# A change to a kernel

A Trainium2 kernel in Tile. Each change is traced through the code before it is run; then its result is given, and at the end why.

## The inputs

From the reference program:

~~~python
D_MODEL = 1024
BATCH = 1
SEQ = 1024
DEPTH = 1
DEC_BATCH = 8
DEC_SEQ = 16
PAST_LEN = 512
CHUNK = 64
EPS = 1e-6
A_CHUNK = 128
A_GROUPS = 8
A_WIDTH = D_MODEL
A_GDIM = A_WIDTH // A_GROUPS
B_HEADS = 4
B_DK = 256
B_DV = 512
B_QK = B_HEADS * B_DK
B_V = B_HEADS * B_DV
ROPE_BASE = 10000.0
SPLITS = (A_WIDTH, 2 * A_WIDTH, 2 * A_WIDTH + B_QK, 2 * A_WIDTH + 2 * B_QK,
          2 * A_WIDTH + 2 * B_QK + B_V, 2 * A_WIDTH + 2 * B_QK + 2 * B_V)
IN_COLS = 2 * A_WIDTH + 2 * B_QK + 2 * B_V + 2 * D_MODEL
P_HEADS = 8
P_NKEYS = 128
P_EXPERTS = P_NKEYS * P_NKEYS
P_DKEY = 256
P_HALF = P_DKEY // 2
P_TOPK = 16
P_BLOCK = 256
kernel_name = "hybrid_sgu_retention_peer_stream_step"
_drawn_inputs = setup_inputs
def setup_inputs(seed: int = 0) -> dict:
    key = jax.random.key(seed)
    ks = jax.random.split(key, 21)
    f = jnp.float32
    nrm = lambda k, shape, scale: jax.random.normal(k, shape, f) * scale
    return {
        "x_prompt": nrm(ks[0], (BATCH, SEQ, D_MODEL), 1.0),
        "x_sample": nrm(ks[1], (DEC_BATCH, DEC_SEQ, D_MODEL), 1.0),
        "state_ret": nrm(ks[2], (DEPTH, DEC_BATCH, B_HEADS, B_DK, B_DV), 0.1),
        "w_in": nrm(ks[3], (DEPTH, D_MODEL, IN_COLS), D_MODEL ** -0.5),
        "w_s": nrm(ks[4], (DEPTH, A_GROUPS, A_CHUNK, A_CHUNK), A_CHUNK ** -0.5),
        "b_s": 1.0 + nrm(ks[5], (DEPTH, A_GROUPS, A_CHUNK), 0.02),
        "g_sgu": 1.0 + nrm(ks[6], (DEPTH, A_WIDTH), 0.02),
        "w_proj_a": nrm(ks[7], (DEPTH, A_WIDTH, D_MODEL), A_WIDTH ** -0.5),
        "w_proj_b": nrm(ks[8], (DEPTH, B_V, D_MODEL), B_V ** -0.5),
        "b_gate": nrm(ks[9], (DEPTH, 2 * D_MODEL), 0.01),
        "w_out": nrm(ks[10], (DEPTH, D_MODEL, D_MODEL), D_MODEL ** -0.5),
        "g_mix": 1.0 + nrm(ks[11], (DEPTH, D_MODEL), 0.02),
        "g_ffn": 1.0 + nrm(ks[12], (DEPTH, D_MODEL), 0.02),
        "w_query": nrm(ks[13], (DEPTH, D_MODEL, P_HEADS * P_DKEY), D_MODEL ** -0.5),
        "sub_keys_1": nrm(ks[14], (DEPTH, P_NKEYS, P_HALF), P_HALF ** -0.5),
        "sub_keys_2": nrm(ks[15], (DEPTH, P_NKEYS, P_HALF), P_HALF ** -0.5),
        "expert_u": nrm(ks[16], (DEPTH, P_EXPERTS, D_MODEL), D_MODEL ** -0.5),
        "expert_v": nrm(ks[17], (DEPTH, P_EXPERTS, D_MODEL), D_MODEL ** -0.5),
        "g_final": 1.0 + nrm(ks[18], (D_MODEL,), 0.02),
    }
def setup_inputs(seed=0):
    import zlib
    import numpy as np
    out = dict(_drawn_inputs(seed))
    spreads = {}
    factors = {'b_s': 8.0,
     'g_sgu': 2.759,
     'b_gate': 8.0,
     'g_ffn': 8.0,
     'w_query': 4.169,
     'sub_keys_1': 4.204,
     'sub_keys_2': 4.248,
     'expert_u': 4.605,
     'expert_v': 4.128,
     'g_final': 2.899}
    for name, (base, spread) in spreads.items():
        noise = np.random.default_rng([zlib.crc32(name.encode()), seed]).standard_normal(out[name].shape)
        drawn = base * np.exp(spread * noise) if base else spread * noise
        out[name] = __import__('jax').numpy.asarray(drawn.astype(out[name].dtype))
    for name, factor in factors.items():
        out[name] = (out[name] * factor).astype(out[name].dtype)
    return out
~~~

## The kernel

This version passes the check below. Parts that the changes do not touch are left out, as marked.

~~~python
from contextlib import ExitStack
import concourse.bass as bass
import concourse.tile as tile
from concourse import mybir
from concourse._compat import with_exitstack
F32 = mybir.dt.float32
F32R = mybir.dt.float32r
BF16 = mybir.dt.bfloat16
I32 = mybir.dt.int32
U32 = mybir.dt.uint32
AF = mybir.ActivationFunctionType
OP = mybir.AluOpType
AX = mybir.AxisListType
P = 128
D = 1024
KD = D // P
NTILE = 9
HEADS, DK, DV = 4, 256, 512
PH, NKEYS, TOPK = 8, 128, 16
HK = PH * TOPK
NB, LS = 8, 16
PAST = 512
EPS = 1e-6
GAMMA = [1.0 - 2.0 ** (-5.0 - h) for h in range(HEADS)]
U_IN, U_PA, U_PB, U_OUT, U_Q, N_UNITS = 0, 80, 88, 104, 112, 128
C_GMIX, C_GSGU, C_BG, C_SK1, C_SK2 = 0, 8, 16, 32, 160
N_VEC = 288
K_KDP, K_EPP, K_DMP, K_TRI, K_IOTA, K_ID = 0, 4, 8, 520, 648, 776
N_CST = 904
S_KDS, S_EPS, S_DMS, S_TRS = 0, 32, 36, 548
N_SMP = 676
GROUPS = [[0], [1, 2, 3, 4], [5, 6, 7, 8]]
JOBS = [("g", 0), ("p", 1), ("g", 2), ("p", 3), ("g", 4), ("p", 7), ("p", 8), ("g", 5), ("g", 6)]
DENSE = [t for kind, t in JOBS if kind == "p"]
TD = len(DENSE) * P
LT = 16
BE = 4
@with_exitstack
def step_kernel(ctx: ExitStack, tc: tile.TileContext, x, state, wall, wst, bs, rows, vec, cst, smp, cosd, sind, euv,
                eud, evd,
                y_p, y_s, st_p, st_s, sgu_s):
    nc = tc.nc
    ctx.enter_context(tc.manual_schedule())
    const = ctx.enter_context(tc.tile_pool(name="const", bufs=1))
    dr = ctx.enter_context(tc.tile_pool(name="dr", bufs=1, space=bass.MemoryType.DRAM))
    peer = ctx.enter_context(tc.tile_pool(name="peer", bufs=1))
    wp = ctx.enter_context(tc.tile_pool(name="wp", bufs=2))
    trunk_sb, trunk_ps = ExitStack(), ExitStack()
    act = trunk_sb.enter_context(tc.tile_pool(name="act", bufs=1))
    gp = trunk_ps.enter_context(tc.tile_pool(name="gp", bufs=2, space=bass.MemoryType.PSUM))
    sp = trunk_ps.enter_context(tc.tile_pool(name="sp", bufs=4, space=bass.MemoryType.PSUM))
    mm, tr = nc.tensor.matmul, nc.tensor.transpose
    cs = const.tile([P, N_CST], F32, name="cs")
    nc.sync.dma_start(cs, cst)
    vc = const.tile([P, N_VEC], F32, name="vc")
    nc.sync.dma_start(vc, vec)
    ident = cs[:, K_ID:K_ID + P]
    sk = [vc[:, C_SK1:C_SK1 + P], vc[:, C_SK2:C_SK2 + P]]
    hb = const.tile([P, 16], F32, name="hb")
    nc.vector.tensor_scalar(hb, vc[:, C_BG:C_BG + 16], 0.5, None, op0=OP.mult)
    epst = const.tile([P, 1], F32, name="epst")
    nc.vector.memset(epst, EPS)
    gfin = const.tile([P, D], F32, name="gfin")
    nc.sync.dma_start(gfin, row_bcast(rows, 2))
    xsp, tsp, ssp = [], [], []
    for i in range(NTILE):
        xsp.append(dr.tile([P, D], F32, name=f"xsp{i}"))
        tsp.append(dr.tile([P, D], F32, name=f"tsp{i}"))
        ssp.append(dr.tile([P, PH, 2 * P], F32, name=f"ssp{i}"))
    pdr = dr.tile([TD // LT, P, NKEYS * LT], F32, name="pdr")
    iota = const.tile([P, TOPK], BF16, name="iota")
    nc.vector.tensor_copy(iota, cs[:, K_IOTA:K_IOTA + TOPK])
    stsp = [dr.tile([P, 2, DV], F32, name=f"stsp{h}") for h in range(HEADS)]
    order = []
    for g in range(len(GROUPS)):
        for h in range(HEADS):
            for b in (8 + h, 12 + h, 16 + 2 * h, 17 + 2 * h, 24 + 2 * h, 25 + 2 * h):
                order += [U_IN + 2 * b, U_IN + 2 * b + 1]
# ... lines 79 to 86 left out
        order += [U_OUT + i for i in range(8)] + [U_Q + i for i in range(16)]
    per = len(order) // len(GROUPS)
    whole = lambda n: len(GROUPS[n // per]) == 1
    NRAW, NPART, NBK = 2, 3, 3
    wst_ = {"take": 0, "load": 0, "split": 0}
    raws, parts = {}, {}
    def load(n):
        u, whole_tag = order[n], ("wraw", "whi", "wlo")[n % 3]
        t = wp.tile([P, 4, 256], F32, name="wraw", **({"tag": whole_tag} if whole(n) else {}),
                    bufs=NPART if whole(n) and n % 3 else NRAW)
        nc.sync.dma_start(t, wall[u])
        return t
    def take():
        n = wst_["take"]
        wst_["take"] += 1
        while wst_["split"] < min(n + 2, len(order)):
# ... lines 103 to 110 left out
            else:
                hi = wp.tile([P, 4, 256], F32R, name="whi", bufs=NPART)
                lo = wp.tile([P, 4, 256], F32R, name="wlo", bufs=NPART)
# ... lines 114 to 118 left out
    def products(w, a):
        return [(w[0], a[0])] if len(a) == 1 else [(w[0], a[0]), (w[1], a[0]), (w[0], a[1])]
    late = []
    def store(out, src, after=2):
        late.append([after, out, src])
    def flush(all_=False):
        for e in late:
            e[0] -= 1
        while late and (all_ or late[0][0] <= 0):
            _, out, src = late.pop(0)
            nc.sync.dma_start(out, src)
    def mm_us(n, parts=3):
        return n / 2400.0 * (4 if parts == 1 else 1)
    def gemm_f(acts, T, base, nk=2):
        ps = gp.tile([P, 2, 512], F32, name="gps")
# ... lines 134 to 144 left out
    def gemm_t(acts, nt, base):
        ps = gp.tile([P, 4, 256], F32, name="gps")
# ... lines 147 to 157 left out
        return ps[:, :nt]
    def split(parts, src, scale=None):
        if scale is None:
            nc.scalar.copy(parts[0], src)
        else:
            nc.scalar.activation(parts[0], src, AF.Copy, scale=scale)
        if len(parts) == 1:
            return
        if scale is None:
            nc.vector.tensor_tensor(parts[1], src, parts[0].bitcast(F32), op=OP.subtract)
        else:
            nc.vector.scalar_tensor_tensor(parts[1], src, scale, parts[0].bitcast(F32), op0=OP.mult, op1=OP.subtract)
    def sumsq(src, dst):
        junk = gp.tile([P, D], F32, name="gps")
        nc.scalar.activation(junk, src, AF.Square, accum_out=dst)
    def rstd_of(r, ssq, n, bias):
        nc.scalar.activation(r, ssq, AF.Sqrt, scale=1.0 / n, bias=bias)
        nc.vector.reciprocal(r, r)
    def pair_tiles(pool, T, tag, k=KD):
        return [pool.tile([P, k, T], F32R if T > P else F32, name=f"{tag}{j}", tag=f"{tag}{j}")
                for j in range(2 if T > P else 1)]
    def trunk(gi):
        tl = GROUPS[gi]
        nt = len(tl)
        T = nt * P
        sample = tl[0] == 0
        hT = pair_tiles(act, T, "h")
        with tc.tile_pool(name="p0", bufs=1) as pl:
            xt = pl.tile([P, nt, D], F32, name="xt")
            ss = pl.tile([P, 4], F32, name="ss")
# ... lines 188 to 193 left out
            for k in range(KD):
                ps = sp.tile([P, 512], F32, name="sps")
# ... lines 196 to 199 left out
        with tc.tile_pool(name="pm", bufs=1) as pm:
            pb = pm.tile([P, KD, T], F32, name="pb")
            with tc.tile_pool(name="p1", bufs=1) as pl:
                yield from retention(pl, tl, nt, T, sample, hT, pb)
            with tc.tile_pool(name="p2", bufs=1) as pl:
# ... lines 205 to 208 left out
        with tc.tile_pool(name="p3", bufs=1) as py:
            tT = pair_tiles(py, T, "y")
            with tc.tile_pool(name="p4", bufs=1) as pl:
                yield from project(pl, tl, nt, T, mT, tT)
                flush(True)
            with tc.tile_pool(name="p5", bufs=1) as pl:
                yield from query(pl, tl, nt, T, tT)
                flush(True)
    def retention(pl, tl, nt, T, sample, hT, pb):
        cosT = pl.tile([P, T], F32, name="cosT")
        sinT = pl.tile([P, T], F32, name="sinT")
        nc.sync.dma_start(cosT, cosd[:, tl[0] * P:tl[0] * P + T])
        nc.sync.dma_start(sinT, sind[:, tl[0] * P:tl[0] * P + T])
        cos2 = cosT[:, None, :].to_broadcast([P, 2, T])
        sin2 = sinT[:, None, :].to_broadcast([P, 2, T])
        if sample:
            cm = pl.tile([P, S_TRS], F32, name="cm")
            nc.sync.dma_start(cm, smp[:, :S_TRS])
            qm = pl.tile([P, 2, NB, 2 * LS], F32, name="qm")
            nc.vector.memset(qm, 0.0)
        def rotary(ps, name):
            a = pl.tile([P, 2, T], F32, name=name)
            b = pl.tile([P, 2, T], F32, name="rot", tag="sg")
            nc.vector.tensor_tensor(a, ps, cos2, op=OP.mult)
            nc.vector.tensor_tensor(b, ps, sin2, op=OP.mult)
            nc.vector.tensor_tensor(a[:, 0], a[:, 0], b[:, 1], op=OP.subtract)
            nc.vector.tensor_tensor(a[:, 1], a[:, 1], b[:, 0], op=OP.add)
            return a
        def finish(o):
            ybT = pair_tiles(pl, T, "y", 4)
            for i in range(nt):
                ps = sp.tile([P, 4, P], F32, name="sps")
                for k in range(4):
                    tr(ps[:, k], o[:, i, k * P:(k + 1) * P], ident)
                split([t[:, :, i * P:(i + 1) * P] for t in ybT], ps)
            return ybT
        def merge_b(ybT, h):
            for cb in range(4):
                dst = pb[:, 2 * cb:2 * cb + 2]
                if h == HEADS - 1:
                    th = pl.tile([P, 2, T], F32, name="th", tag="sg")
# ... lines 250 to 261 left out
        for h in range(HEADS):
# ... lines 263 to 267 left out
            v = pl.tile([P, nt, DV], F32, name="v")
# ... lines 269 to 271 left out
            sc = pl.tile([P, nt, P], F32, name="sc")
            kt = pl.tile([P, nt, 256], F32, name="kt")
            for i, t in enumerate(tl):
                cols = slice(i * P, (i + 1) * P)
                ps = sp.tile([P, 512], F32, name="sps")
# ... lines 277 to 282 left out
                if t == 0:
                    nc.scalar.copy(kt[:, i], ps[:, P:3 * P])
                    for c in range(2):
                        qv = q[:, c, cols].rearrange("p (b a l) -> p b a l", a=2, l=LS)
                        dv = qm[:, c].rearrange("p (b a) m -> p b a m", a=2)
                        for a in range(2):
                            nc.vector.tensor_copy(dv[:, :, a, a * LS:(a + 1) * LS], qv[:, :, a])
                else:
                    nc.scalar.activation(kt[:, i], ps[:, P:3 * P], AF.Copy, scale=cs[:, K_KDP + h:K_KDP + h + 1])
                yield 0.6
            ss = pl.tile([P, 4], F32, name="ss", bufs=2)
            S = None
            if tl[0] > 1:
                S = pl.tile([P, 2, DV], F32, name="S")
                nc.sync.dma_start(S, stsp[h])
            for i, t in enumerate(tl):
                cols = slice(i * P, (i + 1) * P)
                po = sp.tile([P, DV], F32, name="sps")
                if t == 0:
                    mm(po, sc[:, i], v[:, i], start=True, stop=False)
                    for b in range(NB):
                        c0 = S_KDS + h * NB + b
                        for c in range(2):
                            Sb = pl.tile([P, DV], F32, name="Sb", bufs=6)
                            nc.sync.dma_start(Sb, state[b, h, c * P:(c + 1) * P])
                            kb = pl.tile([P, P], F32, name="kb", bufs=2)
                            nc.scalar.activation(kb, kt[:, i, c * P:(c + 1) * P], AF.Copy, scale=cm[:, c0:c0 + 1])
                            pu = sp.tile([P, DV], F32, name="sps")
                            mm(pu, kb, v[:, i], start=True, stop=True)
                            r = 2 * LS * (b // 2)
                            mm(po[r:r + 2 * LS], qm[:, c, b], Sb, start=False, stop=b % 2 == 1 and c == 1)
                            nc.vector.scalar_tensor_tensor(Sb, Sb, GAMMA[h] ** LS, pu, op0=OP.mult, op1=OP.add)
                            store(st_s[b, h, c * P:(c + 1) * P], Sb, 1)
                        yield 3.5
                else:
                    mm(po, sc[:, i], v[:, i], start=True, stop=S is None)
                    pus = []
                    for c in range(2):
                        pu = sp.tile([P, DV], F32, name="sps")
                        mm(pu, kt[:, i, c * P:(c + 1) * P], v[:, i], start=True, stop=True)
                        pus.append(pu)
                    if S is not None:
                        for c in range(2):
                            mm(po, q[:, c, cols], S[:, c], start=False, stop=c == 1)
                        for c in range(2):
                            nc.vector.scalar_tensor_tensor(S[:, c], S[:, c], GAMMA[h] ** P, pus[c],
                                                           op0=OP.mult, op1=OP.add)
                    else:
                        S = pl.tile([P, 2, DV], F32, name="S")
# ... lines 332 to 340 left out
            rr = pl.tile([P, 4], F32, name="rr", bufs=2)
            ep, e = (cm, S_EPS + h) if sample else (cs, K_EPP + h)
            rstd_of(rr[:, :nt], ss[:, :nt], DV, ep[:, e:e + 1])
            for j in range(2):
                ps = yield from gemm_t(hT, nt, U_IN + 2 * (24 + 2 * h + j))
                sg = pl.tile([P, nt, 256], F32, name="sg", tag="sg")
# ... lines 347 to 354 left out
    def gating(pl, tl, nt, T, sample, hT, pb):
        va = pl.tile([P, nt, D], F32, name="va")
        wsb = {}
        if sample:
            trs = pl.tile([P, P], F32, name="trs")
            nc.sync.dma_start(trs, smp[:, S_TRS:S_TRS + P])
            w16 = pl.tile([P, 8, LS], F32, name="w16")
            for n in range(NB):
                nc.sync.dma_start(w16[n * LS:(n + 1) * LS], wst[:, :LS, :LS].rearrange("g m n -> m g n"))
        def prefetch_ws(g):
            if g < 8:
                bsb = pl.tile([P, P], F32, name="bsb", bufs=2)
                nc.sync.dma_start(bsb, row_bcast(bs, slice(g, g + 1)))
                ws = pl.tile([P, P], F32, name="ws", bufs=2)
                if sample:
                    r16 = lambda a: a.rearrange("p (b l) -> p b l", l=LS)
                    nc.vector.tensor_tensor(r16(ws), r16(trs), w16[:, g, None, :].to_broadcast([P, NB, LS]), op=OP.mult)
                else:
                    nc.sync.dma_start(ws, wst[g])
                    nc.vector.tensor_tensor(ws, ws, cs[:, K_TRI:K_TRI + P], op=OP.mult)
                wsb[g] = ws, bsb
# ... lines 376 to 380 left out
        ss = pl.tile([P, 4], F32, name="ss")
# ... lines 382 to 385 left out
        if sample:
            for j in range(2):
                cols = slice(j * 512, (j + 1) * 512)
                grow = pl.tile([P, 512], F32, name="grow", bufs=2)
# ... lines 390 to 393 left out
        for b in range(4):
            ups = yield from gemm_f(hT, T, U_IN + 2 * b)
            for c in range(2):
                g = 2 * b + c
                uT = pl.tile([P, T], F32, name="uT", bufs=2)
# ... lines 399 to 401 left out
                ps = sp.tile([P, 512], F32, name="sps")
                for i, t in enumerate(tl):
                    mm(ps[:, i * P:(i + 1) * P], va[:, i, g * P:(g + 1) * P], ws, start=True, stop=True)
                yt = pl.tile([P, T], F32, name="yt")
# ... lines 406 to 413 left out
        for cb in range(4):
            ps = yield from gemm_f(hT, T, U_IN + 2 * (32 + cb))
            th = []
            for c in range(2):
                j = 2 * cb + c
                th.append(pl.tile([P, T], F32, name="th", tag="uT", bufs=2))
# ... lines 420 to 425 left out
    def project(pl, tl, nt, T, mT, tT):
        grow = pl.tile([P, D], F32, name="grow")
        nc.sync.dma_start(grow, row_bcast(rows, 1))
        x1 = pl.tile([P, nt, D], F32, name="x1")
# ... lines 430 to 435 left out
        ss = pl.tile([P, 4], F32, name="ss")
        for i, t in enumerate(tl):
            sumsq(x1[:, i], ss[:, i:i + 1])
            rstd_of(ss[:, i:i + 1], ss[:, i:i + 1], D, epst)
            tt = pl.tile([P, D], F32, name="tt", bufs=2)
            nc.vector.scalar_tensor_tensor(tt, x1[:, i], ss[:, i:i + 1], grow, op0=OP.mult, op1=OP.mult)
            store(xsp[t], x1[:, i])
            store(tsp[t], tt, 1)
            for j in range(2):
                ps = sp.tile([P, 4, P], F32, name="sps")
# ... lines 446 to 449 left out
    def query(pl, tl, nt, T, tT):
        def scores(h, qh):
            for i, t in enumerate(tl):
                ps = sp.tile([P, 2, P], F32, name="sps")
                for c in range(2):
                    mm(ps[:, c], qh[:, c, i * P:(i + 1) * P], sk[c], start=True, stop=True)
                st = pl.tile([P, 2, P], F32, name="st", bufs=2 * nt)
                nc.scalar.copy(st, ps)
                store(ssp[t][:, h], st.rearrange("p a b -> p (a b)"), 1)
        prev = None
        for h in range(PH):
            qh = pl.tile([P, 2, T], F32, name="qh", bufs=2)
            nc.scalar.copy(qh, (yield from gemm_f(tT, T, U_Q + 2 * h)))
            if prev:
                scores(*prev)
# ... lines 465 to 468 left out
    GB, AHEAD, LAG = 4, 2, 1
    PACE = [4.2]
    ready = set()
    T_ = {}
    def topk_units(kind, t):
        d = T_[t] = {}
        if kind == "g":
            d["x"] = peer.tile([P, D], F32, name="tx", bufs=2)
            nc.sync.dma_start(d["x"], tsp[t])
            d["acc"] = peer.tile([P, D], F32, name="acc", bufs=2)
            nc.sync.dma_start(d["acc"], xsp[t])
            d["idx"] = peer.tile([P, HK], I32, name="idx", bufs=2)
            d["s"] = peer.tile([P, HK], F32, name="sdot", bufs=2)
        d["w"] = peer.tile([P, HK], F32, name="w", bufs=2)
        v12 = peer.tile([P, 2, PH, TOPK], F32, name="v12")
        i12 = peer.tile([P, 2, PH, TOPK], BF16, name="i12")
        tmp = peer.tile([P, P], F32, name="ktmp")
        sc = {}
        def load_s(h):
            if h < PH:
                sc[h] = peer.tile([P, 2 * P], F32, name="s12", bufs=2)
                nc.sync.dma_start(sc[h], ssp[t][:, h])
        def top16(src, tmp, v, ix):
            nc.vector.max(v[:, :8], src)
            nc.vector.max_index(ix[:, :8], v[:, :8], src)
            nc.vector.match_replace(tmp, v[:, :8], src, -3.0e38)
            nc.vector.max(v[:, 8:], tmp)
            nc.vector.max_index(ix[:, 8:], v[:, 8:], tmp)
        load_s(0)
        load_s(1)
        for h in range(PH):
            iu = peer.tile([P, 2, TOPK], U32, name="iu")
            for c in range(2):
                top16(sc[h][:, c * P:(c + 1) * P], tmp, v12[:, c, h], iu[:, c])
            nc.vector.tensor_copy(i12[:, :, h], iu)
            load_s(h + 2)
            yield 2.5
        cand = peer.tile([P, PH, 64], F32, name="cand", tag="oh")
        lo = 0
        for i0, i1, nj in ((0, 1, 16), (1, 4, 8), (4, 8, 4), (8, 16, 1)):
            ni = i1 - i0
            nc.vector.tensor_tensor(cand[:, :, lo:lo + ni * nj].rearrange("p h (i j) -> p h i j", j=nj),
                                    v12[:, 0, :, i0:i1, None].to_broadcast([P, PH, ni, nj]),
                                    v12[:, 1, :, None, :nj].to_broadcast([P, PH, ni, nj]), op=OP.add)
            lo += ni * nj
        vals = peer.tile([P, PH, TOPK], F32, name="vals")
        pos = peer.tile([P, PH, TOPK], U32, name="pos")
        for h in range(PH):
            top16(cand[:, h], tmp[:, :64], vals[:, h], pos[:, h])
# ... lines 518 to 521 left out
        pf, fi = (peer.tile([P, HK], F32, name=n) for n in ("pf", "fi"))
        sh = peer.tile([P, HK], U32, name="sh")
        ij = peer.tile([P, 2, HK], BF16, name="ij")
        ts, stt, tt = nc.vector.tensor_scalar, nc.vector.scalar_tensor_tensor, nc.vector.tensor_tensor
        nc.vector.tensor_copy(pf, pos)
        ts(sh, pos, 3, None, op0=OP.logical_shift_right)
        ts(fi, sh, -1.0, 0.0, op0=OP.add, op1=OP.max)
        ts(sh, pos, 2, None, op0=OP.logical_shift_right)
        stt(fi, sh, -6.0, fi, op0=OP.add, op1=OP.max)
        stt(fi, pf, -48.0, fi, op0=OP.add, op1=OP.max)
        nc.vector.tensor_copy(ij[:, 0], fi)
        tt(pf, pf, fi, op=OP.subtract)
        m = peer.tile([P, HK], F32, name="m", tag="sh")
        for lim, mul, out in ((8.0, 3.0, pf), (4.0, 4.0, pf), (1.0, 8.0, ij[:, 1])):
            ts(m, fi, lim, mul, op0=OP.min, op1=OP.mult)
            tt(out, pf, m, op=OP.subtract)
        yield 2.0
        e = d["e"] = peer.tile([P, 2, HK], F32, name="e12")
        for c in range(2):
            for q in range(2):
                n, hh = HK // 2, PH // 2
                hs = slice(q * n, (q + 1) * n)
                oh = peer.tile([P, n, TOPK], BF16, name="oh")
# ... lines 545 to 550 left out
        if kind == "g":
            stt(m, e[:, 0], float(NKEYS), e[:, 1], op0=OP.mult, op1=OP.add)
            nc.vector.tensor_copy(d["idx"], m)
        w3 = d["w"].rearrange("p (h k) -> p h k", k=TOPK)
        sm = peer.tile([P, PH], F32, name="sm")
        tt(w3, vals, vals[:, :, 0:1].to_broadcast([P, PH, TOPK]), op=OP.subtract)
        nc.scalar.activation(d["w"], d["w"], AF.Exp)
        nc.vector.tensor_reduce(sm, w3, axis=AX.X, op=OP.add)
        nc.vector.reciprocal(sm, sm)
        tt(w3, w3, sm[:, :, None].to_broadcast([P, PH, TOPK]), op=OP.mult)
        yield 1.0
    queue = []
    def dots(t, j, b):
        d = T_[t]
        nc.vector.tensor_tensor_reduce(out=b[:, :D], in0=b[:, :D], in1=d["x"], op0=OP.mult, op1=OP.add,
                                       scale=1.0, scalar=0.0, accum_out=d["s"][:, j:j + 1])
        nc.scalar.activation(d["s"][:, j:j + 1], d["s"][:, j:j + 1], AF.Gelu_apprx_tanh)
        nc.scalar.activation(d["s"][:, j:j + 1], d["s"][:, j:j + 1], AF.Copy, scale=d["w"][:, j:j + 1])
    def gathered(n_left):
        if len(queue) > AHEAD and queue[AHEAD] is not None:
            dots(*queue[AHEAD])
        if len(queue) > AHEAD + LAG:
            last = queue.pop()
            if last is not None:
                t, j, b = last
                d = T_[t]
                nc.vector.scalar_tensor_tensor(d["acc"], b[:, D:], d["s"][:, j:j + 1], d["acc"], op0=OP.mult, op1=OP.add)
                if j == HK - 1:
                    out_norm(d["acc"], d["x"], t)
                    del T_[t]
    def gather(t):
        d = T_[t]
        for j in range(HK):
            b = peer.tile([P, 2 * D], F32, name="gat", bufs=GB)
            nc.gpsimd.indirect_dma_start(out=b, out_offset=None, in_=euv,
                                         in_offset=bass.IndirectOffsetOnAxis(ap=d["idx"][:, j:j + 1], axis=0))
            queue.insert(0, (t, j, b))
            gathered(1)
            yield PACE[0]
    def drain():
        for _ in range(AHEAD + LAG + 1):
            queue.insert(0, None)
            gathered(0)
        queue.clear()
    def expand(t):
        d = T_.pop(t)
        ps = sp.tile([P, 3, P], F32, name="sps")
        tr(ps[:, 0], d["e"][:, 0], ident)
        tr(ps[:, 1], d["e"][:, 1], ident)
        tr(ps[:, 2], d["w"], ident)
        eT = peer.tile([P, 3, P], F32, name="eT")
        nc.scalar.copy(eT, ps)
        io = cs[:, K_IOTA:K_IOTA + P]
        st = None
        def products(c, ab):
            nonlocal st
            if c % 2 == 0:
                st = peer.tile([P, NKEYS, LT], F32, name="gat", bufs=GB)
            for q in range(2):
                ps = sp.tile([P, 4, P], F32, name="sps")
                for j in range(4):
                    mm(ps[:, j], ab[:, 0, 4 * q + j], ab[:, 1, 4 * q + j], start=True, stop=True)
                k = 8 * (c % 2) + 4 * q
                nc.scalar.copy(st[:, :, k:k + 4].rearrange("p e t -> p t e"), ps)
            if c % 2:
                nc.gpsimd.dma_start(pdr[DENSE.index(t) * (P // LT) + c // 2], st.rearrange("p e t -> p (e t)"))
        last = None
        for c in range(2 * P // LT):
            ab = peer.tile([P, 2, 8, P], F32, name="gat", bufs=GB)
            nc.vector.tensor_tensor(ab[:, 1], eT[:, 1, 8 * c:8 * c + 8, None].to_broadcast([P, 8, P]),
                                    io[:, None, :].to_broadcast([P, 8, P]), op=OP.is_equal)
            for j in range(8):
                k = 8 * c + j
                nc.vector.tensor_scalar(ab[:, 0, j], io, eT[:, 0, k:k + 1], eT[:, 2, k:k + 1],
                                        op0=OP.is_equal, op1=OP.mult)
            if last:
                products(*last)
            last = c, ab
            yield 4.0
        products(*last)
    def out_norm(acc, junk, t):
        r = peer.tile([P, 1], F32, name="rfin")
        nc.scalar.activation(junk, acc, AF.Square, accum_out=r)
        rstd_of(r, r, D, epst)
        nc.vector.scalar_tensor_tensor(acc, acc, r, gfin, op0=OP.mult, op1=OP.mult)
        nc.sync.dma_start(y_s if t == 0 else y_p[t - 1], acc)
    expanded = set()
    def jobs():
        pre = None
        for n, (kind, t) in enumerate(JOBS):
            if pre is None:
                while t not in ready:
                    yield None
                pre = topk_units(kind, t)
            for c in pre:
                yield c
            pre = None
            i = 0
            nxt = JOBS[n + 1] if n + 1 < len(JOBS) else (None, None)
            for c in (gather if kind == "g" else expand)(t):
                yield c
                i += 1
                if nxt[1] in ready and i % (4 if kind == "g" else 1) == 0:
                    if pre is None:
                        pre = topk_units(*nxt)
                    next(pre, None)
            if kind == "p":
                expanded.add(t)
            elif nxt[0] != "g":
                drain()
    side = jobs()
    tm = ts = 0.0
    def run_side(limit):
        nonlocal ts
        while ts < limit:
            try:
                c = next(side)
            except StopIteration:
                return
            if c is None:
                ts = limit
                return
            ts += c
    def advance(c):
        nonlocal tm
        tm += c
        flush()
        run_side(tm)
    for gi in range(len(GROUPS)):
        for c in trunk(gi):
            advance(c)
        ready.update(GROUPS[gi])
    trunk_sb.close()
    dq = ctx.enter_context(tc.tile_pool(name="dq", bufs=1))
    dense_sb = ExitStack()
    dt = dense_sb.enter_context(tc.tile_pool(name="dt", bufs=1))
    prep = ExitStack()
    dx = prep.enter_context(tc.tile_pool(name="dx", bufs=2))
    tT = [dt.tile([P, KD, TD], F32R, name=f"tT{j}") for j in range(2)]
    for n, t in enumerate(DENSE):
        xt = dx.tile([P, D], F32, name="dx")
        nc.sync.dma_start(xt, tsp[t])
        for j in range(2):
            ps = sp.tile([P, 4, P], F32, name="sps")
            for k in range(4):
                tr(ps[:, k], xt[:, (4 * j + k) * P:(4 * j + k + 1) * P], ident)
            split([w[:, 4 * j:4 * j + 4, n * P:(n + 1) * P] for w in tT], ps)
    while len(expanded) < len(DENSE):
        c = next(side)
# ... lines 700 to 703 left out
    dp = dense_sb.enter_context(tc.tile_pool(name="dp", bufs=1))
    dps = ctx.enter_context(tc.tile_pool(name="dps", bufs=1, space=bass.MemoryType.PSUM))
    outs = [(n, j) for j in range(2) for n in range(len(DENSE))]
    held, blocked = outs[:6], outs[6:]
    res = {o: dps.tile([P, 512], F32, name=f"res{o[0]}{o[1]}") for o in held}
    oacc = {o: dq.tile([P, 512], F32, name=f"oacc{o[0]}{o[1]}") for o in blocked}
    eu, ev, G, raw = {}, {}, {}, {}
    pt = None
    def fetch(e):
        if e < NKEYS:
            for name, src in (("eu", eud), ("ev", evd)):
                raw[name, e] = wp.tile([P, D], F32, name="wraw", bufs=NRAW)
                nc.sync.dma_start(raw[name, e], src[e].rearrange("p k e -> p (k e)") if name == "eu" else src[e])
    def split_u(e):
        if e < NKEYS:
            eu[e] = [wp.tile([P, D], F32R, name=n, bufs=NPART) for n in ("whi", "wlo")]
            split(eu[e], raw.pop(("eu", e)))
    def split_v(e):
        r = raw.pop(("ev", e))
        ev[e] = []
        for j in range(2):
            h = [dp.tile([P, 512], F32R, name=f"ev{j}{m}", bufs=(2, NBK + 1)[j]) for m in range(2)]
            split(h, r[:, 512 * j:512 * j + 512])
            ev[e].append(h)
    def value(ps, o, e, start, stop):
        n, j = o
        g, w = [p[:, n * P:(n + 1) * P] for p in G[e]], ev[e][j]
        pr = [(g[0], w[0]), (g[0], w[1]), (g[1], w[0])]
        for i, (x, y) in enumerate(pr):
            mm(ps, x, y, start=start and i == 0, stop=stop and i == 2)
    def block(o, es):
        ps = dps.tile([P, 512], F32, name="blk")
        for e in es:
            value(ps, o, e, e == es[0], e == es[-1])
        if es[0] == 0:
            nc.vector.tensor_copy(oacc[o], ps)
        else:
            nc.vector.tensor_tensor(oacc[o], oacc[o], ps, op=OP.add)
# ... lines 742 to 745 left out
    for e in range(NKEYS + 1):
        if e < NKEYS:
            if e % BE == 0:
                pt = dp.tile([P, TD // LT, BE, LT], F32, name="pt", bufs=2)
                nc.sync.dma_start(pt.rearrange("p c e t -> p c (e t)"),
                                  pdr[:, :, e * LT:(e + BE) * LT].rearrange("c p f -> p c f"))
            ps = dps.tile([P, TD], F32, name="S")
# ... lines 753 to 760 left out
            a = dp.tile([P, TD], F32, name="a", bufs=2)
# ... lines 762 to 764 left out
            G[e] = [dp.tile([P, TD], F32R, name=f"g{m}", bufs=NBK + 1) for m in range(2)]
# ... lines 766 to 769 left out
        if e:
            for o in held:
                value(res[o], o, e - 1, e == 1, e == NKEYS)
            if e % NBK == 0 or e == NKEYS:
                es = list(range((e - 1) // NBK * NBK, e))
                if len(blocked) > 0:
                    block(blocked[0], es)
                if len(blocked) > 1:
                    todo.append((blocked[1], es))
            advance(us)
    while todo:
        block(*todo.pop())
    dense_sb.close()
    dx = ctx.enter_context(tc.tile_pool(name="dz", bufs=2))
    for n, t in enumerate(DENSE):
        xt = dx.tile([P, D], F32, name="dx")
        nc.sync.dma_start(xt, xsp[t])
        for j in range(2):
            h = slice(512 * j, 512 * j + 512)
            nc.vector.tensor_tensor(xt[:, h], xt[:, h], oacc[n, j] if (n, j) in oacc else res[n, j], op=OP.add)
        out_norm(xt, dx.tile([P, D], F32, name="djunk"), t)
    run_side(1e9)
def row_bcast(a, r, cols=None):
    v = a[r] if cols is None else a[r, cols]
    return bass.AP(tensor=v.tensor, offset=v.offset, ap=[[0, P]] + [list(p) for p in v.ap])
def constants():
    import numpy as np
# ... lines 797 to 800 left out
    tri = m[None, :] >= m[:, None]
    for h in range(HEADS):
        g = GAMMA[h]
        c[:, K_KDP + h] = g ** (P - 1 - m) / 16
        c[:, K_EPP + h] = EPS / g ** (2 * (m + 1))
        c[:, K_DMP + h * P:K_DMP + (h + 1) * P] = np.where(tri, g ** (-(m[:, None] + 1)) / 16, 0)
        for b in range(NB):
            d[:, S_KDS + h * NB + b] = np.where(m // LS == b, g ** (LS - 1 - m % LS) / 16, 0)
        d[:, S_EPS + h] = EPS / g ** (2 * (m % LS + 1))
        d[:, S_DMS + h * P:S_DMS + (h + 1) * P] = np.where(tri & same, g ** (-(m[:, None] % LS + 1)) / 16, 0)
    c[:, K_TRI:K_TRI + P] = tri
    d[:, S_TRS:S_TRS + P] = tri & same
    c[:, K_IOTA:K_IOTA + P] = m
# ... lines 814 to 816 left out
    ang = (pos.astype(np.float32)[None, :] * inv[:, None]).astype(f)
    return [v.astype(np.float32) for v in (c, d, np.cos(ang), np.sin(ang))]
def units(w):
    r, c = w.shape
    return w.reshape(r // 512, 4, P, c // 256, 256).transpose(3, 0, 2, 1, 4).reshape(-1, P, 4, 256)
_OUTS = [((8, P, D), "float32"), ((P, D), "float32"), ((HEADS, DK, DV), "float32"),
         ((NB, HEADS, DK, DV), "float32"), ((P, D), "float32")]
_SHAPES = [(1, 1024, D), (NB, LS, D), (1, 1, HEADS, DK, DV), (1, NB, HEADS, DK, DV), (1, NB, LS, D)]
def kernel(**inputs):
# ... lines 826 to 847 left out
    for name, v in ins.items():
        v = np.ascontiguousarray(v)
        arrays[f"in_{name}_dram"] = v
        args.append(nc.dram_tensor(f"in_{name}_dram", v.shape, mybir.dt.from_np(v.dtype), kind="ExternalInput").ap())
    for i, (shape, dtype) in enumerate(_OUTS):
        dt = mybir.dt.from_np(np.dtype(dtype))
        args.append(nc.dram_tensor(f"out_{i}_dram", shape, dt, kind="ExternalOutput").ap())
# ... lines 855 to 859 left out
~~~

## The check

Each version is built for the chip and then run in the instruction-level simulator with its race detector on. The run must end, and the outputs must be finite and agree with the reference within bounds. A version can fail by a data race, a semaphore race, a deadlock, NaN or inf, wrong values, a read of memory that it has not written, or a refusal by the build. The simulator fills memory that was never written with NaN and refuses most reads of bytes that still belong to an earlier tile. Tile gives a tile its slot at its first write; tiles of one tag take their slots in the order in which the code first writes them, while other ready work may be reordered; a deadlock over slots is found when the kernel is built.

## Change 1, to the kernel above

~~~diff
--- before.py
+++ after.py
@@ -30,8 +30,8 @@
 S_KDS, S_EPS, S_DMS, S_TRS = 0, 32, 36, 548
 N_SMP = 676
 GROUPS = [[0], [1, 2, 3, 4], [5, 6, 7, 8]]
-JOBS = [("g", 0), ("p", 1), ("g", 2), ("p", 3), ("g", 4), ("p", 7), ("p", 8), ("g", 5), ("g", 6)]
-DENSE = [t for kind, t in JOBS if kind == "p"]
+GATHER, DENSE = [0, 1, 2, 5, 6], [3, 4, 7, 8]
+LATE = [t for t in DENSE if t in GROUPS[-1]]
 TD = len(DENSE) * P
 LT = 16
 BE = 4
@@ -60,8 +60,6 @@
     nc.vector.tensor_scalar(hb, vc[:, C_BG:C_BG + 16], 0.5, None, op0=OP.mult)
     epst = const.tile([P, 1], F32, name="epst")
     nc.vector.memset(epst, EPS)
-    gfin = const.tile([P, D], F32, name="gfin")
-    nc.sync.dma_start(gfin, row_bcast(rows, 2))
     xsp, tsp, ssp = [], [], []
     for i in range(NTILE):
         xsp.append(dr.tile([P, D], F32, name=f"xsp{i}"))
@@ -69,7 +67,7 @@
         ssp.append(dr.tile([P, PH, 2 * P], F32, name=f"ssp{i}"))
     pdr = dr.tile([TD // LT, P, NKEYS * LT], F32, name="pdr")
     iota = const.tile([P, TOPK], BF16, name="iota")
-    nc.vector.tensor_copy(iota, cs[:, K_IOTA:K_IOTA + TOPK])
+    nc.scalar.mul(iota, cs[:, K_IOTA:K_IOTA + TOPK], -1.0)
     stsp = [dr.tile([P, 2, DV], F32, name=f"stsp{h}") for h in range(HEADS)]
     order = []
     for g in range(len(GROUPS)):
@@ -224,6 +222,13 @@
         if sample:
             cm = pl.tile([P, S_TRS], F32, name="cm")
             nc.sync.dma_start(cm, smp[:, :S_TRS])
+            Sbs = {}
+            def load_state(n):
+                for m in range(n if n > 6 else 0, min(n + 1, HEADS * NB * 2)):
+                    Sbs[m] = pl.tile([P, DV], F32, name="Sb", bufs=12)
+                    j, c = divmod(m, 2)
+                    nc.sync.dma_start(Sbs[m], state[j % NB, j // NB, c * P:(c + 1) * P])
+            load_state(5)
             qm = pl.tile([P, 2, NB, 2 * LS], F32, name="qm")
             nc.vector.memset(qm, 0.0)
         def rotary(ps, name):
@@ -303,8 +308,8 @@
                     for b in range(NB):
                         c0 = S_KDS + h * NB + b
                         for c in range(2):
-                            Sb = pl.tile([P, DV], F32, name="Sb", bufs=6)
-                            nc.sync.dma_start(Sb, state[b, h, c * P:(c + 1) * P])
+                            load_state(2 * (h * NB + b) + c + 6)
+                            Sb = Sbs.pop(2 * (h * NB + b) + c)
                             kb = pl.tile([P, P], F32, name="kb", bufs=2)
                             nc.scalar.activation(kb, kt[:, i, c * P:(c + 1) * P], AF.Copy, scale=cm[:, c0:c0 + 1])
                             pu = sp.tile([P, DV], F32, name="sps")
@@ -312,7 +317,7 @@
                             r = 2 * LS * (b // 2)
                             mm(po[r:r + 2 * LS], qm[:, c, b], Sb, start=False, stop=b % 2 == 1 and c == 1)
                             nc.vector.scalar_tensor_tensor(Sb, Sb, GAMMA[h] ** LS, pu, op0=OP.mult, op1=OP.add)
-                            store(st_s[b, h, c * P:(c + 1) * P], Sb, 1)
+                            nc.gpsimd.dma_start(st_s[b, h, c * P:(c + 1) * P], Sb)
                         yield 3.5
                 else:
                     mm(po, sc[:, i], v[:, i], start=True, stop=S is None)
@@ -455,7 +460,11 @@
                     mm(ps[:, c], qh[:, c, i * P:(i + 1) * P], sk[c], start=True, stop=True)
                 st = pl.tile([P, 2, P], F32, name="st", bufs=2 * nt)
                 nc.scalar.copy(st, ps)
-                store(ssp[t][:, h], st.rearrange("p a b -> p (a b)"), 1)
+                st = st.rearrange("p a b -> p (a b)")
+                if t in LATE:
+                    top_keys(t, h, st)
+                else:
+                    store(ssp[t][:, h], st, 1)
         prev = None
         for h in range(PH):
             qh = pl.tile([P, 2, T], F32, name="qh", bufs=2)
@@ -470,6 +479,23 @@
     PACE = [4.2]
     ready = set()
     T_ = {}
+    def top16(src, tmp, v, ix):
+        nc.vector.max(v[:, :8], src)
+        nc.vector.max_index(ix[:, :8], v[:, :8], src)
+        nc.vector.match_replace(tmp, v[:, :8], src, -3.0e38)
+        nc.vector.max(v[:, 8:], tmp)
+        nc.vector.max_index(ix[:, 8:], v[:, 8:], tmp)
+    early = {}
+    def top_keys(t, h, src):
+        if t not in early:
+            early[t] = (peer.tile([P, 2, PH, TOPK], F32, name="v12", bufs=1 + len(LATE)),
+                        peer.tile([P, 2, PH, TOPK], BF16, name="i12", bufs=1 + len(LATE)))
+        v12, i12 = early[t]
+        tmp = peer.tile([P, P], F32, name="ktmp")
+        iu = peer.tile([P, 2, TOPK], U32, name="iu")
+        for c in range(2):
+            top16(src[:, c * P:(c + 1) * P], tmp, v12[:, c, h], iu[:, c])
+        nc.vector.tensor_copy(i12[:, :, h], iu)
     def topk_units(kind, t):
         d = T_[t] = {}
         if kind == "g":
@@ -479,30 +505,20 @@
             nc.sync.dma_start(d["acc"], xsp[t])
             d["idx"] = peer.tile([P, HK], I32, name="idx", bufs=2)
             d["s"] = peer.tile([P, HK], F32, name="sdot", bufs=2)
-        d["w"] = peer.tile([P, HK], F32, name="w", bufs=2)
-        v12 = peer.tile([P, 2, PH, TOPK], F32, name="v12")
-        i12 = peer.tile([P, 2, PH, TOPK], BF16, name="i12")
-        tmp = peer.tile([P, P], F32, name="ktmp")
+        d["w"] = peer.tile([P, HK], F32, name="w", bufs=3)
         sc = {}
         def load_s(h):
             if h < PH:
                 sc[h] = peer.tile([P, 2 * P], F32, name="s12", bufs=2)
                 nc.sync.dma_start(sc[h], ssp[t][:, h])
-        def top16(src, tmp, v, ix):
-            nc.vector.max(v[:, :8], src)
-            nc.vector.max_index(ix[:, :8], v[:, :8], src)
-            nc.vector.match_replace(tmp, v[:, :8], src, -3.0e38)
-            nc.vector.max(v[:, 8:], tmp)
-            nc.vector.max_index(ix[:, 8:], v[:, 8:], tmp)
-        load_s(0)
-        load_s(1)
-        for h in range(PH):
-            iu = peer.tile([P, 2, TOPK], U32, name="iu")
-            for c in range(2):
-                top16(sc[h][:, c * P:(c + 1) * P], tmp, v12[:, c, h], iu[:, c])
-            nc.vector.tensor_copy(i12[:, :, h], iu)
-            load_s(h + 2)
-            yield 2.5
+        if t not in early:
+            load_s(0)
+            load_s(1)
+            for h in range(PH):
+                top_keys(t, h, sc[h])
+                load_s(h + 2)
+                yield 2.5
+        v12, i12 = early.pop(t)
         cand = peer.tile([P, PH, 64], F32, name="cand", tag="oh")
         lo = 0
         for i0, i1, nj in ((0, 1, 16), (1, 4, 8), (4, 8, 4), (8, 16, 1)):
@@ -514,6 +530,7 @@
         vals = peer.tile([P, PH, TOPK], F32, name="vals")
         pos = peer.tile([P, PH, TOPK], U32, name="pos")
         for h in range(PH):
+            tmp = peer.tile([P, P], F32, name="ktmp")
             top16(cand[:, h], tmp[:, :64], vals[:, h], pos[:, h])
             if h % 2:
                 yield 1.5
@@ -566,7 +583,8 @@
                                        scale=1.0, scalar=0.0, accum_out=d["s"][:, j:j + 1])
         nc.scalar.activation(d["s"][:, j:j + 1], d["s"][:, j:j + 1], AF.Gelu_apprx_tanh)
         nc.scalar.activation(d["s"][:, j:j + 1], d["s"][:, j:j + 1], AF.Copy, scale=d["w"][:, j:j + 1])
-    def gathered(n_left):
+    ends = []
+    def gathered():
         if len(queue) > AHEAD and queue[AHEAD] is not None:
             dots(*queue[AHEAD])
         if len(queue) > AHEAD + LAG:
@@ -576,8 +594,12 @@
                 d = T_[t]
                 nc.vector.scalar_tensor_tensor(d["acc"], b[:, D:], d["s"][:, j:j + 1], d["acc"], op0=OP.mult, op1=OP.add)
                 if j == HK - 1:
-                    out_norm(d["acc"], d["x"], t)
+                    ends.append([3, out_norm(d["acc"], d["x"], t)])
                     del T_[t]
+        for e in ends:
+            e[0] -= 1
+        if ends and ends[0][0] == 0:
+            ends.pop(0)[1]()
     def gather(t):
         d = T_[t]
         for j in range(HK):
@@ -585,12 +607,12 @@
             nc.gpsimd.indirect_dma_start(out=b, out_offset=None, in_=euv,
                                          in_offset=bass.IndirectOffsetOnAxis(ap=d["idx"][:, j:j + 1], axis=0))
             queue.insert(0, (t, j, b))
-            gathered(1)
+            gathered()
             yield PACE[0]
     def drain():
-        for _ in range(AHEAD + LAG + 1):
+        for _ in range(AHEAD + LAG + 4):
             queue.insert(0, None)
-            gathered(0)
+            gathered()
         queue.clear()
     def expand(t):
         d = T_.pop(t)
@@ -598,8 +620,10 @@
         tr(ps[:, 0], d["e"][:, 0], ident)
         tr(ps[:, 1], d["e"][:, 1], ident)
         tr(ps[:, 2], d["w"], ident)
-        eT = peer.tile([P, 3, P], F32, name="eT")
-        nc.scalar.copy(eT, ps)
+        eT = peer.tile([P, 4, P], F32, name="eT")
+        nc.scalar.mul(eT[:, :2], ps[:, :2], -1.0)
+        nc.scalar.copy(eT[:, 2], ps[:, 2])
+        nc.scalar.mul(eT[:, 3], ps[:, 2], -1.0)
         io = cs[:, K_IOTA:K_IOTA + P]
         st = None
         def products(c, ab):
@@ -621,43 +645,68 @@
                                     io[:, None, :].to_broadcast([P, 8, P]), op=OP.is_equal)
             for j in range(8):
                 k = 8 * c + j
-                nc.vector.tensor_scalar(ab[:, 0, j], io, eT[:, 0, k:k + 1], eT[:, 2, k:k + 1],
-                                        op0=OP.is_equal, op1=OP.mult)
+                if j % 2:
+                    nc.vector.tensor_scalar(ab[:, 0, j], io, eT[:, 0, k:k + 1], eT[:, 2, k:k + 1],
+                                            op0=OP.is_equal, op1=OP.mult)
+                else:
+                    nc.scalar.activation(ab[:, 0, j], io, AF.Square, scale=-1.0, bias=eT[:, 0, k:k + 1])
+                    nc.scalar.activation(ab[:, 0, j], ab[:, 0, j], AF.Relu, scale=eT[:, 3, k:k + 1],
+                                         bias=eT[:, 2, k:k + 1])
             if last:
                 products(*last)
             last = c, ab
             yield 4.0
         products(*last)
     def out_norm(acc, junk, t):
-        r = peer.tile([P, 1], F32, name="rfin")
+        r = peer.tile([P, 1], F32, name="rfin", bufs=2)
         nc.scalar.activation(junk, acc, AF.Square, accum_out=r)
         rstd_of(r, r, D, epst)
-        nc.vector.scalar_tensor_tensor(acc, acc, r, gfin, op0=OP.mult, op1=OP.mult)
-        nc.sync.dma_start(y_s if t == 0 else y_p[t - 1], acc)
+        nc.sync.dma_start(junk, row_bcast(rows, 2))
+        def end():
+            nc.vector.scalar_tensor_tensor(acc, acc, r, junk, op0=OP.mult, op1=OP.mult)
+            nc.sync.dma_start(y_s if t == 0 else y_p[t - 1], acc)
+        return end
     expanded = set()
     def jobs():
-        pre = None
-        for n, (kind, t) in enumerate(JOBS):
-            if pre is None:
-                while t not in ready:
-                    yield None
-                pre = topk_units(kind, t)
-            for c in pre:
-                yield c
-            pre = None
-            i = 0
-            nxt = JOBS[n + 1] if n + 1 < len(JOBS) else (None, None)
-            for c in (gather if kind == "g" else expand)(t):
-                yield c
-                i += 1
-                if nxt[1] in ready and i % (4 if kind == "g" else 1) == 0:
-                    if pre is None:
-                        pre = topk_units(*nxt)
-                    next(pre, None)
-            if kind == "p":
-                expanded.add(t)
-            elif nxt[0] != "g":
-                drain()
+        left, wait = list(GATHER), [t for t in DENSE]
+        cur = pre = gen = None
+        while left or wait or cur:
+            due = next((t for t in wait if t in ready), None)
+            if gen is None and due is not None:
+                gen = "p", due, topk_units("p", due)
+            if gen is None and left and left[0] in ready and pre is None and len(T_) < 2 and not ends:
+                gen = "g", left[0], topk_units("g", left.pop(0))
+            if gen:
+                kind, t, units = gen
+                n = 1 if kind == "p" and t in LATE else 4
+                c = None
+                for _ in range(n if cur is None else 1):
+                    c = next(units, None)
+                    if c is None:
+                        break
+                    yield c
+                if c is None:
+                    gen = None
+                    if kind == "g":
+                        pre = t
+                    else:
+                        drain()
+                        for c in expand(t):
+                            yield c
+                        wait.remove(t)
+                        expanded.add(t)
+            if cur is None and pre is not None:
+                cur, pre = gather(pre), None
+            if cur:
+                for _ in range(4 if gen is None or gen[1] not in LATE else 1):
+                    c = next(cur, None)
+                    if c is None:
+                        cur = None
+                        break
+                    yield c
+            elif gen is None and pre is None:
+                yield None
+        drain()
     side = jobs()
     tm = ts = 0.0
     def run_side(limit):
@@ -696,7 +745,7 @@
                 tr(ps[:, k], xt[:, (4 * j + k) * P:(4 * j + k + 1) * P], ident)
             split([w[:, 4 * j:4 * j + 4, n * P:(n + 1) * P] for w in tT], ps)
     while len(expanded) < len(DENSE):
-        c = next(side)
+        c = next(side) or 0.0
         ts += c
         tm += c
     prep.close()
@@ -787,7 +836,7 @@
         for j in range(2):
             h = slice(512 * j, 512 * j + 512)
             nc.vector.tensor_tensor(xt[:, h], xt[:, h], oacc[n, j] if (n, j) in oacc else res[n, j], op=OP.add)
-        out_norm(xt, dx.tile([P, D], F32, name="djunk"), t)
+        out_norm(xt, dx.tile([P, D], F32, name="djunk"), t)()
     run_side(1e9)
 def row_bcast(a, r, cols=None):
     v = a[r] if cols is None else a[r, cols]
@@ -810,7 +859,7 @@
         d[:, S_DMS + h * P:S_DMS + (h + 1) * P] = np.where(tri & same, g ** (-(m[:, None] % LS + 1)) / 16, 0)
     c[:, K_TRI:K_TRI + P] = tri
     d[:, S_TRS:S_TRS + P] = tri & same
-    c[:, K_IOTA:K_IOTA + P] = m
+    c[:, K_IOTA:K_IOTA + P] = -m
     c[:, K_ID:K_ID + P] = np.eye(P)
     pos = np.concatenate([PAST + np.arange(P) % LS, np.arange((NTILE - 1) * P)]).astype(f)
     inv = (1.0 / 10000.0 ** (np.arange(P) / (P - 1.0))).astype(np.float32)
~~~

### Trace

1. Hunks in order.
- `JOBS` becomes `GATHER=[0,1,2,5,6]`, `DENSE=[3,4,7,8]`, `LATE=[7,8]`; `TD` stays 512.
- `gfin` leaves `const`.
- `iota` (BF16) is written by `nc.scalar.mul(..., -1.0)`.
- `load_state` prefetches `Sb` (12 slots) into the dict `Sbs`; the first call is `load_state(5)`.
- The sample loop calls `load_state(idx+6)` and `Sbs.pop(idx)`.
- The `st_s` store moves to `nc.gpsimd.dma_start`.
- `scores` calls `top_keys` for tiles 7 and 8.
- `top16` and `top_keys` are hoisted; `v12` and `i12` get 3 slots; `ktmp` and `iu` are made per call.
- `w` gets 3 slots; a new `ktmp` is made per head in the second top16.
- `ends` defers the end of `out_norm`; `drain` runs 7 steps.
- `eT` grows to `[P,4,P]`; even `j` of `ab[:,0]` move to ScalarE.
- `out_norm` loads the gain row into `junk`; `rfin` gets 2 slots.
- `jobs` is rewritten; `next(side) or 0.0`; the last `out_norm(...)()` is called at once.
- The constant `K_IOTA` becomes `-m`.

2. Does every state chunk get loaded before it is popped? The range is `range(n if n > 6 else 0, min(n + 1, 64))`, and idx = `2*(h*NB+b)+c` runs 0..63. The mapping `j, c = divmod(m, 2)`, `state[j % NB, j // NB]` gives b = j%8 and h = j//8, which matches idx.
- `load_state(5)`: 5 > 6 is false, so m = 0..5 are loaded.
- idx 0: `load_state(6)`. 6 > 6 is false, so the range is 0..6, not 6..6. Chunks 0..5 are loaded a second time into new tiles that replace the dict entries, and chunk 6 is loaded.
- idx 1: `load_state(7)` loads m=7. idx 30 loads m=36. idx 57 loads m=63. idx 58..63 have empty ranges.

Every pop finds its key and the right data. The side effect is six tiles that are written and never read.

3. Does the double load exhaust the 12 `Sb` slots? Number the tiles in write order. Tiles 1–6 come from `load_state(5)`, tiles 7–13 from `load_state(6)`. Tile 13 needs one slot back. A release depends on all accessors of the tile. The only accessor of tile 1 is its own `nc.sync.dma_start`, so its slot frees when that DMA completes. That DMA is earlier on the sync queue and waits on nothing written later, so tile 13 waits for it and goes on. Tiles 14–18 (m=7..11) likewise take the slots of tiles 2–6. Tile 19 (m=12, issued at idx 6) needs tile 7 (m=0). Its last accessor is the `nc.gpsimd.dma_start(st_s..., Sb)` written at idx 0, which is earlier in the code. In steady state 7 chunks are live out of 12. The cost is six wasted loads and no cycle.

4. `st_s` store. GpSimd issues a plain DMA from an SBUF tile, F32 to F32, which is legal. It is written after the `scalar_tensor_tensor` that updates `Sb`, so Tile orders it. During group 0 `ready` is empty, so no gather shares that queue.

5. Signs of the iota. `cs[:, K_IOTA:]` now holds −m. The BF16 `iota` is −(−m) = 0..15, exact, so its use in lines 545–550 (left out) sees the same values as before. In `expand`, `io` = −m and `eT[:, :2]` = −e, so both `is_equal` tests are unchanged.
- Even `j`: `Square(-1*io + bias)` = (m − e)². Then `Relu(scale*x + bias)` = relu(w − w·(m−e)²).
- At m = e the result is w. At |m−e| = 1 it is fma(1, −w, w) = 0. Beyond that it is negative and gives 0, since the softmax weight w ≥ 0.
- The Trainium skill (ScalarE: Activation LUTs) gives square and relu a budget of 1 ULP, so any residue is near 1e-7·w.
- All four rows of `eT` are written before the loop, and all three readers of `ps` are on ScalarE.

6. `v12`/`i12` slots. Tiles 7 and 8 take theirs at head 0 of group 2's `query` and hold them past `early.pop`, which comes after `ready.update`. That leaves one slot for the side jobs. Only one `gen` exists at a time, and a job's readers of `v12` and `i12` all lie inside its `topk_units`. They are therefore written before the next job's first write. After group 2, `due` picks 7 and then 8 before "g" 5. Three slots suffice.

7. `ktmp` and `iu` have one slot each. `top_keys` has no yield inside it, and in the second loop `tmp` is made and used before `yield 1.5`. A call from `scores` therefore never lands between a tile's write and its last read. `top_keys` is defined before `trunk` first runs. `src` is `st`, which is read on VectorE after `nc.scalar.copy(st, ps)`.

8. `jobs`, by hand.
- After group 0: "g" 0 is generated, then gathered.
- After group 1: "p" 3, then "p" 4, each followed by `drain` and `expand`. Then "g" 1, and "g" 2 while tile 1 gathers.
- `tx`, `acc`, `idx` and `sdot` have 2 slots. A new "g" needs `len(T_) < 2 and not ends`. `del T_[t]` comes together with `ends.append`, so the new load is written only after `end()` of the tile two back.
- `w`: at most `cur`, `pre` and one "p" are live, which is 3 of 3.
- `e12` has one slot. A "g" job reads it inside `topk_units`, and a "p" job reads it in `expand` directly after.
- `gat` has 4 slots. `drain()` empties the queue before `expand`, even mid-gather. Each entry passes index 2 (dots) before it is popped at index 3. Inside `expand`, two `ab` tiles and one `st` are live.

9. Do all `ends` fire? An entry is appended at 3 and decremented in the same call, so it reaches 0 two calls later. Entries are a whole tile apart unless a drain intervenes, and each fires on its own count. In the last `drain`, entry j=127 starts at index 0 and is popped on step 3. `end()` runs on step 5 of 7. If tile 1 finishes while `pre` holds tile 2, that gather starts at once and supplies the calls. The loop cannot spin with `ends` stuck, because tile 0's leftovers are drained before `expand(3)`.

10. `junk` reuse. `Square` writes `junk`, the DMA then overwrites it with row 2, and `end()` reads it. Tile tracks that write-after-write. For gathered tiles `junk` is `d["x"]`, whose last `dots` came earlier in the code. `rfin`: a dense `out_norm` completes inline while at most one gather end is pending, which is 2 of 2.

11. Space. Always-live growth per partition is `v12` +2048, `i12` +1024, `w` +512 and `eT` +512, plus a few bytes for `rfin`, against −4096 for `gfin`. The net is about zero. `Sb` grows from 12 KiB to 24 KiB, but only in the T=128 group, whose tiles sized by `T` or `nt` are each a quarter of the T=512 size. The total cannot be formed, since those tiles are partly left out.

12. Weighing. The off-by-one at `n > 6` is real, but its unread tiles free on their own DMA. The riskiest new access is the reload of the `acc`/`tx` slots around the deferred `end()`, and `len(T_) < 2 and not ends` closes it. The residual risks are the slot order under `manual_schedule` in lines left out, and the space total. The forecast is a pass.

Verdict before the run: it passes the check (chance of passing: 66 in 100).

### Result

The version produced NaN or inf.

~~~text
output 0 (1, 1024, 1024): relative error nan (under 2e-2 is asked for); farthest at (0, 640, 0): nan for -0.45313045382499695; 131072 of 1048576 elements are not finite
output 1 (8, 16, 1024): relative error 1.946e-05 (under 2e-2 is asked for); farthest at (3, 11, 572): -2.022976875305176 for -2.023902416229248
output 2 (1, 1, 4, 256, 512): relative error 1.053e-05 (under 2e-2 is asked for); farthest at (0, 0, 3, 130, 252): -0.13619691133499146 for -0.13603387773036957
output 3 (1, 8, 4, 256, 512): relative error 6.651e-06 (under 2e-2 is asked for); farthest at (0, 3, 1, 130, 503): -0.6529903411865234 for -0.6529558897018433
output 4 (1, 8, 16, 1024): relative error 9.992e-07 (under 2e-2 is asked for); farthest at (0, 3, 4, 90): 17.31989288330078 for 17.31985855102539
~~~

## Trying a fix

The 131072 non-finite elements of output 0 are 128 rows of 1024, one whole tile. Row 640 starts `y_p[5]`, so the tile is 6, the last of `GATHER`. The rewritten `jobs` pops 6 from `left` while `cur` gathers tile 5; when its `topk_units` end, 6 stands only in `pre`. Once `cur` runs out it becomes None, `left` and `wait` are empty, and `while left or wait or cur` ends before `gather(pre)` is called. The last `drain` finishes tile 5 only, so `y_p[5]` is never written and keeps its NaN. Tile 2 escapes because `left` still holds 5. A repair can keep the loop alive for `pre`, and for an unfinished `gen`, which has the same gap. `pre` needs an explicit None test, since tile 0 is falsy.

~~~diff
--- before.py
+++ after.py
@@ -671,5 +671,5 @@
         left, wait = list(GATHER), [t for t in DENSE]
         cur = pre = gen = None
-        while left or wait or cur:
+        while left or wait or cur or gen or pre is not None:
             due = next((t for t in wait if t in ready), None)
             if gen is None and due is not None:
~~~

With `pre` = 6 the loop runs again and starts `gather(6)`, whose first steps finish tile 5. The last `drain` pops j = 127 on step 3 and calls `end()` on step 5 of 7, so `y_p[5]` is written. No tile or slot is added: tiles 5 and 6 fill the two `tx` and `acc` slots. Gathering lasts longer beside the dense phase, so a pending `rfin` at its end is a small risk. A pass is likely. Chance of passing: 90 in 100.

The patched version passed the check.

The pass confirms that tile 6 went missing at the loop's exit; it does not prove the `gen` term alone, and the patched version was not run on a chip. The patch cures the fault and leaves the rest of the change as it was. The try's "No tile or slot is added" holds for slots only: `gather(6)` now writes 128 more `gat` tiles, and its end one more `rfin`, into slots that exist. For this `GATHER` a plain `or pre` would also keep the loop alive, since `left` is not empty while `pre` is 0; the None test is the general form. That tile 6 stands "only in `pre`" by then rests partly on the yields in lines 545 to 550, left out. The test `n > 6`, which loads six chunks twice, could be mended to `n > 5`.

## Why change 1 failed

By the code of `jobs`, a tile of `GATHER` whose `topk_units` have begun has left `left`, and until its gather starts only `gen` or `pre` of the variables in `jobs` holds it. The loop condition counts neither, and the `drain()` after the loop starts no gather. Before the change, `for n, (kind, t) in enumerate(JOBS)` visited every tile whatever its state. A chip would be harmed too: the program contains no store for those rows (not run).

The trace in hindsight. Step 8 ran `jobs` by hand only up to "Then "g" 1, and "g" 2 while tile 1 gathers", and no step visited the `while` condition on the last trips. Step 9 stated "If tile 1 finishes while `pre` holds tile 2, that gather starts at once". That hand-over needs another trip, which it gets there because `left` is not yet empty; the same hand-over from tile 5 was not tried. Step 9 counted the last `drain` on the unchecked assumption that every tile had been gathered. Step 12 took the slot order and the space total for the only residual risks, and so its forecast was wrong. The printed `left.pop(0)` at the start of a job, set beside the condition, shows the early exit.

The counts in steps 2 and 9 hold on recount. The double load named in step 2 remains in the patched version and has no part in this result.

To carry over. When a fixed list of jobs is replaced by a `while` loop over state variables, follow each job that can come last through every variable that can hold it. Check that from each of them either the loop condition or the code after the loop, as `drain` does here for `queue` and `ends`, carries the job on to its output store.
